# A change to a kernel

A Trainium2 kernel in Tile. Each change is traced through the code before it is run; then its result is given, and at the end why.

## The inputs

From the reference program:

~~~python
D_MODEL = 1024
BATCH = 1
SEQ = 512
DEPTH = 1
HG_WIDTH = D_MODEL // 2
HG_HEAD_DIM = 128
HG_HEADS = HG_WIDTH // HG_HEAD_DIM
ML_WIDTH = D_MODEL - HG_WIDTH
ML_V_DIM = 128
ML_HEADS = ML_WIDTH // ML_V_DIM
ML_QK_DIM = ML_V_DIM // 2
D_MIX = HG_WIDTH + ML_WIDTH
CONV_WIDTH = 4
D_FF = 2816
CHUNK = 64
EPS = 1e-6
SPLIT_SIZES = (HG_WIDTH, HG_WIDTH, HG_WIDTH, HG_WIDTH,
               ML_HEADS * ML_QK_DIM, ML_HEADS * ML_QK_DIM,
               ML_WIDTH, ML_WIDTH,
               ML_HEADS, ML_HEADS)
D_IN = 4 * HG_WIDTH + 2 * ML_HEADS * ML_QK_DIM + 2 * ML_WIDTH + 2 * ML_HEADS
PLE_DIM = 256
FFN_RES_WEIGHT = 0.5
NORM_EPS = 1e-6
Q_BLOCK = 128
MLA_HEADS = 8
MLA_NOPE = 64
MLA_ROPE = 32
MLA_QK = MLA_NOPE + MLA_ROPE
MLA_V = 64
Q_LORA = 384
KV_LORA = 256
ROPE_BASE = 10000.0
SB_HEADS = 8
SB_HEAD_DIM = 64
SB_WIDTH = SB_HEADS * SB_HEAD_DIM
MLA_WIDTH = MLA_HEADS * MLA_V
COL_CQ = Q_LORA
COL_CKV = KV_LORA
COL_KROPE = MLA_ROPE
COL_SB = 3 * SB_WIDTH
def setup_inputs(seed=0):
    out = dict(first_inputs(seed))
    for name, value in second_inputs(seed + 1).items():
        if name != "x":
            out[name + "_2"] = value
    return out
def setup_inputs(seed=0):
    import zlib
    import numpy as np
    out = dict(_drawn_inputs(seed))
    spreads = {}
    factors = {'conv_b': 4.801,
     'ffn1_norm_2': 8.0,
     'mix_norm_2': 8.0,
     'q_latent_norm_2': 8.0,
     'kv_latent_norm_2': 8.0,
     'q_head_norm_2': 8.0,
     'k_head_norm_2': 8.0,
     'ffn2_norm_2': 23.198,
     'ple_norm_2': 64.0,
     'p_2': 2.772,
     'w_ple_gate_2': 4.148,
     'w_ple_proj_2': 2.77}
    for name, (base, spread) in spreads.items():
        noise = np.random.default_rng([zlib.crc32(name.encode()), seed]).standard_normal(out[name].shape)
        drawn = base * np.exp(spread * noise) if base else spread * noise
        out[name] = __import__('jax').numpy.asarray(drawn.astype(out[name].dtype))
    for name, factor in factors.items():
        out[name] = (out[name] * factor).astype(out[name].dtype)
    return out
~~~

## The kernel

This version passes the check below. Parts that the changes do not touch are left out, as marked.

~~~python
import math
from contextlib import ExitStack
import numpy as np
import concourse.bass as bass
import concourse.tile as tile
from concourse import mybir
from concourse._compat import with_exitstack
F32 = mybir.dt.float32
F32R = mybir.dt.float32r
BF16 = mybir.dt.bfloat16
I32 = mybir.dt.int32
AF = mybir.ActivationFunctionType
ALU = mybir.AluOpType
AX = mybir.AxisListType
P = 128
T = 512
NT = T // P
D = 1024
KD = D // P
DFF = 2816
KF = DFF // P
EPS = 1e-6
HALVES = (slice(0, 256), slice(256, 512))
ALL = slice(0, 512)
FIRST = (0, DFF, P, DFF + P)
NM = 4
NF = 6
TWO_PI = 2 * math.pi
TWO_PI_PARTS = (6.28125, 0.0019350051879882812, TWO_PI - 6.28125 - 0.0019350051879882812)
INV_FREQ = np.float32(10000.0) ** (-np.arange(0, 32, 2, dtype=np.float32) / np.float32(32))
# ... lines 31 to 38 left out
def block_kernel(ctx, tc, I, out):
    nc = tc.nc
    PSUM = bass.MemoryType.PSUM
    const = ctx.enter_context(tc.tile_pool(name="const", bufs=1))
    act = ctx.enter_context(tc.tile_pool(name="act", bufs=72))
    wraw = ctx.enter_context(tc.tile_pool(name="wraw", bufs=3))
    whi = ctx.enter_context(tc.tile_pool(name="whi", bufs=4))
    wlo = ctx.enter_context(tc.tile_pool(name="wlo", bufs=4))
    tiny = ctx.enter_context(tc.tile_pool(name="tiny", bufs=2))
    banks = {}
    def psum_pools(**spec):
        if "stack" in banks:
            banks["stack"].close()
        st = banks["stack"] = ExitStack()
        banks["nm"] = spec["m"]
        for tag, n in spec.items():
            banks[tag] = st.enter_context(tc.tile_pool(name="ps" + tag, bufs=n, space=PSUM, reuse_waits="tile"))
    psum_pools(m=NF, x=8 - NF)
    ctx.callback(lambda: banks["stack"].close())
    V, S, G, M = nc.vector, nc.scalar, nc.gpsimd, nc.tensor
    def blocks_(a):
        return a.rearrange("p (c n) -> p c n", n=P)
    group = {"load": None, "ins": [], "name": None}
    after = mybir.DependencyInfo(mybir.DependencyClass.NoSync, mybir.DependencyReason.DATA)
    def table(name):
        ld = S.preload_act_table_set(name).ins
        for i in group["ins"]:
            tc.add_manual_dep(ld, i, after, reason="table")
        group["load"], group["ins"], group["name"] = ld.name, [], name
    def use(name):
        if group["name"] != name:
            table(name)
    def lut(out, in_, func, **kw):
        i = S.activation(out, in_, func, **kw).ins
        tc.add_manual_dep(i, group["load"], after, reason="table")
        group["ins"].append(i.name)
    def in_turn(prev, i):
        if prev is not None:
            tc.add_manual_dep(i.ins, prev, after, reason="turn")
        return i.ins.name
    def A(name, dt=F32, shape=(P, T)):
        return act.tile(list(shape), dt, tag="a", name=name)
    def ps(name):
        return banks["m"].tile([P, T], F32, tag="m", name=name)
    def px(name, tag="x"):
        return banks[tag].tile([P, T], F32, tag=tag, name=name)
    x_in = I["x"].rearrange("a t d -> (a t) d")
    xt = {}
    def load_x(ts, h):
        for t in ts:
            xt[t, h] = A(f"xt{t}{h}")
            nc.sync.dma_start(out=xt[t, h], in_=x_in[t * P:(t + 1) * P, h * T:(h + 1) * T])
    def const_tile(name, shape, dt=F32, value=None):
        t = const.tile(list(shape), dt, name=name)
        if value is not None:
            G.memset(t, value)
        return t
    ident = const_tile("ident", (P, P), value=1.0)
    G.affine_select(out=ident, in_=ident, pattern=[[-1, P]], compare_op=ALU.is_equal, fill=0.0, base=0,
                    channel_multiplier=1)
    ones, eps = const_tile("ones", (P, 1), value=1.0), const_tile("eps", (P, 1), value=EPS)
    rows = {}
    pcols = []
    def load_rows(names, tag, eng):
        prow = A("prow" + tag, F32, (P, P))
        n0 = 0
        for name in names:
            ap = I[name]
            if len(ap.shape) == 3:
                ap = ap.rearrange("a b c -> (a b) c")
            n = ap.shape[0] * ap.shape[1] // P
            eng.dma_start(out=prow[n0:n0 + n, :], in_=ap.rearrange("a (k p) -> (a k) p", p=P))
            rows[name] = (tag, n0)
            n0 += n
        o = px("pcol" + tag)
        M.transpose(o[:, 0:n0], prow[0:n0, :], ident[0:n0, 0:n0])
        pc = const.tile([P, n0], F32, name="pcol" + tag)
        V.tensor_copy(pc, o[:, 0:n0])
        rows[tag] = pc
    def cols(name, k0, n):
        tag, o = rows[name]
        return rows[tag][:, o + k0:o + k0 + n]
    def col(name, i=0, k=0, n=1):
        return cols(name, i * n + k, 1)
# ... lines 123 to 130 left out
    hgain, hg32 = const_tile("hgain", (P, 2)), const_tile("hg32", (P, 2, 32))
    invf, posf = const_tile("invf", (P, 16)), const_tile("posf", (P, NT))
    posi = const_tile("posi", (P, NT), I32)
    rtab = const_tile("rtab", (P, 2, 2, NT, 32))
    lmask = {}
    mpos = mposb.rearrange("p (o n) -> p o n", o=1).to_broadcast([P, NT, P])
    def late_constants():
        load_rows(["norm_post", "ffn1_norm_2", "mix_norm_2", "ffn2_norm_2", "ple_norm_2", "hgrn_norm", "mlstm_norm",
                   "conv_w", "conv_b", "hgrn_lb_logits", "q_latent_norm_2", "kv_latent_norm_2"], "b", nc.gpsimd)
        for i, j in ((0, 0), (1, 2)):
            V.tensor_scalar(gph[:, i * KD:(i + 1) * KD], cols("norm_post", j * KD, KD), 0.5, None, ALU.mult)
        V.tensor_copy(identb, ident)
        ii, jj, xx, gt_ = (A(f"ix{i}", I32, (P, P)) for i in range(4))
        G.iota(ii, pattern=[[0, P]], base=0, channel_multiplier=1)
        G.iota(jj, pattern=[[1, P]], base=0, channel_multiplier=0)
        V.tensor_tensor(xx, ii, jj, ALU.bitwise_xor)
        V.tensor_tensor(gt_, jj, ii, ALU.is_gt)
        for lev in (8, 4, 2, 1, 0):
            mk = const.tile([P, P], I32, name=f"lm{lev}")
            if lev:
                V.scalar_tensor_tensor(mk, xx, 2 * lev, gt_, ALU.is_lt, ALU.mult)
            else:
                V.tensor_tensor(mk, ii, jj, ALU.is_equal)
            lmask[lev] = mk.rearrange("p (o n) -> p o n", o=1).to_broadcast([P, NT, P])
        tmpc = A("tmpc", F32, (P, P))
        V.tensor_tensor(tmpc, jj, ii, ALU.is_gt)
        V.tensor_scalar(nts, tmpc, -1e30, None, ALU.mult)
        V.tensor_scalar(nst, tmpc, 1e30, -1e30, ALU.mult, ALU.add)
        V.tensor_tensor(mposb, ii, jj, ALU.is_gt)
        V.tensor_scalar(mposb, mposb, 1e30, None, ALU.mult)
        V.tensor_tensor(tmpc, ii, jj, ALU.is_ge)
        V.tensor_scalar(ntrir, tmpc, -1.0, None, ALU.mult)
        V.tensor_copy(nonesr, nones)
        V.tensor_copy(identr, ident[:, 0:4])
        G.memset(rst, 1.0)
        G.memset(blocks_(rst)[:, :, 0:1], 0.0)
# ... lines 167 to 170 left out
        for j, name in enumerate(("q_head_norm_2", "k_head_norm_2")):
            nc.gpsimd.dma_start(out=hgain[0:64, j:j + 1], in_=I[name][:, 0:64].rearrange("a p -> p a"))
            nc.gpsimd.dma_start(out=hg32[:, j, :], in_=I[name][:, 64:96].to_broadcast([P, 32]))
        for j in range(16):
            G.memset(invf[:, j:j + 1], float(INV_FREQ[j]))
        nc.gpsimd.dma_start(out=posi, in_=I["positions_2"].rearrange("a (c p) -> p (a c)", p=P))
        V.tensor_copy(posf, posi)
        ang, rn, rni = A("ang", F32, (P, 2, NT, 16)), A("rn", F32, (P, 2, NT, 16)), A("rni", I32, (P, 2, NT, 16))
        for t in range(NT):
            V.tensor_scalar(ang[:, 1, t, :], invf, posf[:, t:t + 1], None, ALU.mult)
# ... lines 181 to 191 left out
        for j in range(2):
            g1, g2 = (hg32[:, j, o:o + 16].rearrange("p (t n) -> p t n", t=1).to_broadcast([P, NT, 16]) for o in (0, 16))
            V.tensor_tensor(rtab[:, j, 0, :, 0:16], ang[:, 0], g1, ALU.mult)
            V.tensor_tensor(rtab[:, j, 0, :, 16:32], ang[:, 0], g2, ALU.mult)
            V.scalar_tensor_tensor(rtab[:, j, 1, :, 0:16], ang[:, 1], -1.0, g2, ALU.mult, ALU.mult)
            V.tensor_tensor(rtab[:, j, 1, :, 16:32], ang[:, 1], g1, ALU.mult)
    def wpiece(src, nk, ncol, name):
        raw = wraw.tile([P, nk, ncol], F32, tag="raw", name=name + "_r", padded_shape=None)
        nc.sync.dma_start(out=raw, in_=src.rearrange("(k p) c -> p k c", p=P))
        hi = whi.tile([P, nk, ncol], F32R, tag="hi", name=name + "_h")
        lo = wlo.tile([P, nk, ncol], F32R, tag="lo", name=name + "_l")
        S.activation(hi, raw, AF.Copy)
        V.tensor_tensor(lo, raw, hi.bitcast(F32), ALU.subtract)
        return [(hi[:, k, :], lo[:, k, :]) for k in range(nk)]
    def wcols(w, nk, c0, name, ncol=P):
        r = []
        for k0 in range(0, nk, KD):
            n = min(KD, nk - k0)
            r += wpiece(w[k0 * P:(k0 + n) * P, c0:c0 + ncol], n, ncol, f"{name}_{k0}")
        return r
    def mm3(o, w, u, first, last):
        M.matmul(o, w[0], u[0], start=first, stop=False)
        M.matmul(o, w[0], u[1], start=False, stop=False)
        issued["last"] = M.matmul(o, w[1], u[0], start=False, stop=last).ins.name
    issued = {}
    def lin_narrow(raw, n, us, R, name):
        ws = whi.tile([P, KD, 2 * n], F32R, tag="hi", name=name + "_h")
# ... lines 219 to 221 left out
        for k in range(KD):
            wide = lambda: M.matmul(o[0:2 * n, :], ws[:, k, :], us[k][0], start=k == 0, stop=k == KD - 1)
            if k == 0:
                wide()
            M.matmul(o[0:n, :], ws[:, k, 0:n], us[k][1], start=False, stop=False)
            if k > 0:
                wide()
        a, b = (A(f"{name}_{i}", shape=(n, T)) for i in range(2))
        V.tensor_tensor(a, o[0:n, :], R[0:n, :], ALU.mult)
        V.tensor_tensor(b, o[n:2 * n, :], R[n:2 * n, :], ALU.mult)
        V.tensor_tensor(a, a, b, ALU.add)
        return a
    def lin(w, c0, us, name):
        if (w.tensor.name, c0) in issued:
            return issued.pop((w.tensor.name, c0))
        n = len(us)
        ws = wcols(w, n, c0, name)
        o = ps(name + "_p")
        for k in range(n):
            mm3(o, ws[k], us[k], k == 0, k == n - 1)
        return o
    def lin_ahead(w, cs, ws, us, name):
        n = len(us)
        os = [ps(f"{name}_{c}_p") for c in cs]
        issued.update({(w.tensor.name, c): o for c, o in zip(cs, os)})
        for sl in HALVES:
            for k in range(n):
                for o, wk in zip(os, ws):
                    mm3(o[:, sl], wk[k], [u[:, sl] for u in us[k]], k == 0, k == n - 1)
                yield
    def split(src, name, g=None, into=None, sl=ALL, turn=None, shape=(P, T)):
        hi, lo = into or (A(name + "_h", F32R, shape), A(name + "_l", F32R, shape))
        h, l = hi[:, sl], lo[:, sl]
        if g is None:
            S.activation(h, src, AF.Copy)
            i = V.tensor_tensor(l, src, h.bitcast(F32), ALU.subtract)
        else:
            S.activation(h, src, AF.Copy, scale=g)
            i = V.scalar_tensor_tensor(l, src, g, h.bitcast(F32), ALU.mult, ALU.subtract)
        if turn is not None:
            turn[0] = in_turn(turn[0], i)
        return hi, lo
    def rsqrt_newton(v, n, name):
        y = tiny.tile([P, n], F32, tag="rs_y", name=name + "_y")
        t = tiny.tile([P, n], F32, tag="rs_t", name=name + "_t")
        yi = y.bitcast(I32)
        V.tensor_scalar(yi, v.bitcast(I32), 1, None, ALU.logical_shift_right)
        V.tensor_scalar(yi, yi, -1.0, float(0x5F3759DF), ALU.mult, ALU.add)
        for _ in range(4):
            V.scalar_tensor_tensor(t, y, -0.5, y, ALU.mult, ALU.mult)
            V.tensor_tensor(t, t, v, ALU.mult)
            V.scalar_tensor_tensor(y, t, 1.5, y, ALU.add, ALU.mult)
        return y
    def colsum(parts, o, blocks=range(NT), behind=None):
        for i, c in enumerate(blocks):
            for j, a in enumerate(parts):
                m = M.matmul(o[:, i:i + 1], a[:, c * P:(c + 1) * P], ones, start=j == 0, stop=j == len(parts) - 1)
                in_turn(behind, m)
    def token_rs(parts, n, name, blocks=range(NT), o=None, behind=None):
        if o is None:
            o = px(name + "_ss")
        nb = len(blocks)
        colsum(parts, o, blocks, behind)
        v, y, t = (tiny.tile([P, nb], F32, tag="rs_" + i, name=f"{name}_{i}") for i in "vyt")
# ... lines 286 to 292 left out
    def spread(r, name, o=None):
        if o is None:
            o = px(name + "_sp")
        for c in range(r.shape[1]):
            M.transpose(o[:, c * P:(c + 1) * P], r[:, c:c + 1].to_broadcast([P, P]), ident)
        return o
    class Squares:
        def __init__(self, n, name):
            self.n, self.name = n, name
            self.parts = [A(name + "_acc"), A(name + "_last")]
        def add(self, src, k, sl=ALL):
            acc, q = self.parts
            if k == 0:
                S.activation(acc[:, sl], src, AF.Square)
            elif k == self.n - 1:
                S.activation(q[:, sl], src, AF.Square)
            else:
                q = A(f"{self.name}_sq{k}_{sl.start}")
                S.activation(q[:, sl], src, AF.Square)
                G.tensor_tensor(acc[:, sl], acc[:, sl], q[:, sl], ALU.add)
    class Normed:
        def __init__(self, g, name):
            self.g, self.name = g, name
            self.us = [(A(f"{name}_u{k}h", F32R), A(f"{name}_u{k}l", F32R)) for k in range(KD)]
            self.sq = Squares(KD, name)
        def chunk(self, x, k, sl=ALL, turn=None):
            split(x[k][:, sl], None, self.g(k), self.us[k], sl, turn)
            self.sq.add(x[k][:, sl], k, sl)
        def factor(self):
            acc, q = self.sq.parts
            V.tensor_tensor(acc, acc, q, ALU.add)
            r = token_rs([acc], D, self.name)
            R = A(self.name + "_R")
            V.tensor_copy(R, spread(r, self.name))
            return self.us, R, r
# ... lines 328 to 341 left out
        def out_half(i):
            for m in last:
                o = ps(f"{name}o{m}{i}_p")[:, 0:256]
                for k in range(n):
                    mm3(o, ws[m][k], [u[:, HALVES[i]] for u in us[k]], k == 0, k == n - 1)
                sq.add(o, m, HALVES[i])
                S.activation(ys[m][:, HALVES[i]], o, AF.Copy, scale=post(m))
        def factor(i):
            r = token_rs(sq.parts, D, f"{name}p{i}", range(2 * i, 2 * i + 2), stats[i][:, 256:])
            spread(r, f"{name}p{i}", stats[i])
# ... lines 352 to 356 left out
        wa = [wcols(w2, KD, c, f"{nx.name}_{c}") for c in cs]
        heads = lin_ahead(w2, cs, wa, nx.us, nx.name)
        turn = [None]
        def put(i):
            turn[0] = in_turn(turn[0], i)
# ... lines 362 to 376 left out
        us, R, _ = nx.factor()
# ... lines 378 to 400 left out
    def lin_tok(w, us, c0, ncol, name, done, group=NT, bank=ps):
# ... lines 402 to 404 left out
        for t0 in range(0, NT, group):
            outs = [bank(f"{name}_{t}")[:, 0:ncol] for t in range(t0, t0 + group)]
            for k0 in range(0, nk, per):
# ... lines 408 to 410 left out
                for j in range(n):
                    k = k0 + j
                    uh, ul = us[k]
                    for t, o in zip(range(t0, t0 + group), outs):
                        b = slice(t * P, (t + 1) * P)
                        M.matmul(o, uh[:, b], ws[k0][j][0], start=k == 0, stop=False)
                        M.matmul(o, ul[:, b], ws[k0][j][0], start=False, stop=False)
# ... lines 418 to 424 left out
    def run(g, n=-1):
        while n:
            n -= 1
            if next(g, g) is g:
                return
    class Fillers:
        def __init__(self, parts):
            self.parts = list(parts)
        def step(self):
            while self.parts:
                if next(self.parts[0][1], self) is not self:
                    return
                self.parts.pop(0)
        def need(self, names):
            while self.parts and (names is None or any(n == p for n in names for p, _ in self.parts)):
                run(self.parts.pop(0)[1])
    def blocks(a, n=P):
        return a.rearrange("p (c n) -> p c n", n=n)
    def causal_av(pd, pa, pb, v, o):
        for c in range(NT):
            M.matmul(o[:, c * P:(c + 1) * P], v[c], pd[:, c * P:(c + 1) * P], start=c == 0, stop=False)
        M.matmul(o[:, P:], v[0], pa[:, 0:3 * P], start=False, stop=False)
        M.matmul(o[:, 2 * P:], v[1], pb[:, 0:2 * P], start=False, stop=False)
        M.matmul(o[:, 3 * P:], v[2], pa[:, 3 * P:], start=False, stop=True)
    def mixer1(x, nx, nxt, ahead):
        w = I["w_mix_in"][0]
        us, R, r = nx.factor()
        lgt = [cols("hgrn_lb_logits", 4 * i, 4) for i in range(2)]
        lt = [const.tile([P, 4], F32, name=f"lbt{i}") for i in range(4)]
# ... lines 454 to 463 left out
        H = 4
        fs, gs, ks, qs, cv, gt, heads, st = ({} for _ in range(8))
        hi_v, mv = [], []
        mix = [None] * 8
        ssq = tiny.tile([P, 8, NT], F32, tag="ssq", name="ssq", bufs=1)
        den = tiny.tile([P, 4, NT], F32, tag="den", name="den", bufs=1)
        def head_in(h, nm):
            c0, to = {"f": (512, fs), "q": (0, qs)}[nm]
            o = lin(w, c0 + h * P, us, f"h{nm}{h}")
            a = to[h] = A(f"{nm}{h}")
            V.tensor_tensor(a, o, R, ALU.mult)
            yield
        def silu(a, name):
            e = A(name + "s")
            lut(e, a, AF.Sigmoid)
            V.tensor_tensor(a, a, e, ALU.mult)
        def gate_in(hs):
            for h in hs:
                f = fs[h]
                lut(f, f, AF.Sigmoid)
                V.tensor_scalar(f, f, omlb[:, h:h + 1], lb[:, h:h + 1], ALU.mult, ALU.add)
                k = ks[h] = A(f"k{h}")
                V.tensor_scalar(k, f, -1.0, 1.0, ALU.mult, ALU.add)
            for h in hs:
                silu(qs[h], f"q{h}")
        def decay(hs):
            for h in hs:
                lut(fs[h], fs[h], AF.Ln)
                g = gs[h] = A(f"G{h}")
                V.tensor_tensor_scan(g, rst, fs[h], 0.0, ALU.mult, ALU.add)
        def conv(i):
            o = lin(w, 2048 + i * P, us, f"mqk{i}")
            c = A(f"cv{i}")
            V.tensor_tensor(c, o, R, ALU.mult)
            y = cv[i] = A(f"cy{i}")
            S.activation(y, c, AF.Identity, scale=col("conv_w", 3, i, 4), bias=col("conv_b", 0, i, 4))
            for j in range(1, 4):
                V.scalar_tensor_tensor(y[:, j:], c[:, :T - j], col("conv_w", 3 - j, i, 4), y[:, j:], ALU.mult, ALU.add)
            yield
        def tok_values(c0, name, vs):
            def done(t, o):
                v = A(f"{name}{t}")
                S.activation(v, o, AF.Copy, scale=r[:, t:t + 1])
                vs.append(v)
            yield from lin_tok(w, us, c0, T, name, done)
        def gates():
            raw = wraw.tile([P, KD, 2, 32], F32, tag="raw", name="gw_r")
# ... lines 511 to 514 left out
            z = lin_narrow(raw.rearrange("p k i c -> p k (i c)"), 64, us, R, "gw")
            li, zf = (A(f"grow{i}", shape=(4, T)) for i in range(2))
            S.activation(li, z[0:4, :], AF.Identity, bias=gbias[0:4, :])
            S.activation(zf, z[32:36, :], AF.Identity, bias=gbias[32:36, :])
            yield
            lf, b, c, mx, em = (A(f"ml{i}", shape=(4, T)) for i in range(5))
            S.activation(lf, zf, AF.Abs)
            lut(lf, lf, AF.Exp, scale=-1.0)
            lut(lf, lf, AF.Ln, bias=1.0)
            V.scalar_tensor_tensor(lf, zf, 0.0, lf, ALU.min, ALU.subtract)
            V.tensor_tensor_scan(b, ones[0:4, :].to_broadcast([4, T]), lf, 0.0, ALU.mult, ALU.add)
            V.tensor_tensor(c, li, b, ALU.subtract)
            V.tensor_tensor_scan(mx, zero[0:4, :].to_broadcast([4, T]), c, 0.0, ALU.add, ALU.max)
            V.tensor_tensor(em, b, mx, ALU.add)
            lut(em, em, AF.Exp, scale=-1.0)
            o = px("gcol")
            for t in range(NT):
                M.transpose(o[:, t * 8:t * 8 + 4], c[:, t * P:(t + 1) * P], ident[0:4, 0:4])
                M.transpose(o[:, t * 8 + 4:t * 8 + 8], em[:, t * P:(t + 1) * P], ident[0:4, 0:4])
            gcol = tiny.tile([P, NT, 8], F32, tag="gcol", name="gcol", bufs=1)
            V.tensor_copy(gcol, o[:, 0:NT * 8].rearrange("p (c n) -> p c n", n=8))
            st["gcol"], st["mx"] = gcol, split(mx, "mx", shape=(4, T))
            yield
        def out_gates(j):
            o = lin(w, (1536 if j < 4 else 3072 - 512) + j * P, us, f"mg{j}")
            gt[j] = A(f"gt{j}")
            V.tensor_tensor(gt[j], o, R, ALU.mult)
            yield
        def hgrn(h):
            g, k, q = gs[h], ks[h], qs[h]
            pd = px(f"pd{h}")
            M.matmul(pd, zerob[:, 0:1].to_broadcast([P, P]), zerob[:, 0:1].to_broadcast([P, T]), start=True, stop=True)
            D = A(f"D{h}")
            lev = 64
            while lev >= 1:
                X = A(f"X{h}_{lev}")
                gv, Xv, kv, qv = (a.rearrange("p (n two b) -> p n two b", two=2, b=lev) for a in (g, X, k, q))
                mid = gv[:, :, 0, lev - 1:lev].to_broadcast([P, T // (2 * lev), lev])
                V.tensor_tensor(Xv[:, :, 0, :], mid, gv[:, :, 0, :], ALU.subtract)
                V.tensor_tensor(Xv[:, :, 1, :], gv[:, :, 1, :], mid, ALU.subtract)
                lut(X, X, AF.Exp)
                V.tensor_tensor(Xv[:, :, 0, :], Xv[:, :, 0, :], kv[:, :, 0, :], ALU.mult)
                V.tensor_tensor(Xv[:, :, 1, :], Xv[:, :, 1, :], qv[:, :, 1, :], ALU.mult)
                if lev >= 16:
                    for n in range(T // (2 * lev)):
                        s0 = n * 2 * lev
                        p0 = s0 % P
                        M.matmul(pd[p0:p0 + lev, s0 + lev:s0 + 2 * lev], X[:, s0:s0 + lev],
                                 X[:, s0 + lev:s0 + 2 * lev], start=True, stop=True)
                    if lev == 16:
                        S.activation(D, pd, AF.Copy)
                else:
                    o = px(f"pl{h}_{lev}")
                    for t in range(NT):
                        b_ = slice(t * P, (t + 1) * P)
                        M.matmul(o[:, b_], X[:, b_], X[:, b_], start=True, stop=True)
                    V.copy_predicated(blocks(D), lmask[lev], blocks(o))
                lev //= 2
                yield
            o = px(f"pl{h}_0")
            for t in range(NT):
                b_ = slice(t * P, (t + 1) * P)
                M.matmul(o[:, b_], k[:, b_], q[:, b_], start=True, stop=True)
            V.copy_predicated(blocks(D), lmask[0], blocks(o))
            yield
            kh, qh = A(f"kh{h}"), A(f"qh{h}")
            end = blocks(g)[:, :, P - 1:P]
            V.tensor_tensor(blocks(kh), end.to_broadcast([P, NT, P]), blocks(g), ALU.subtract)
            lut(kh, kh, AF.Exp)
            V.tensor_tensor(kh, kh, k, ALU.mult)
            lut(qh, g, AF.Exp)
            V.tensor_tensor(qh, qh, q, ALU.mult)
            ge = tiny.tile([P, NT], F32, tag="ge", name=f"ge{h}")
            lut(ge.rearrange("p (c o) -> p c o", o=1), end, AF.Exp)
            qx = A(f"qx{h}")
            V.tensor_scalar(qx[:, 0:P], qh[:, 2 * P:3 * P], ge[:, 1:2], None, ALU.mult)
            V.tensor_scalar(qx[:, 2 * P:3 * P], qh[:, 3 * P:4 * P], ge[:, 2:3], None, ALU.mult)
            V.tensor_scalar(qx[:, P:2 * P], qx[:, 2 * P:3 * P], ge[:, 1:2], None, ALU.mult)
            oa, ob = px(f"oa{h}"), px(f"ob{h}")
            M.matmul(oa[:, 0:P], kh[:, 0:P], qh[:, P:2 * P], start=True, stop=True)
            M.matmul(oa[:, P:3 * P], kh[:, 0:P], qx[:, 0:2 * P], start=True, stop=True)
            M.matmul(oa[:, 3 * P:], kh[:, 2 * P:3 * P], qh[:, 3 * P:], start=True, stop=True)
            M.matmul(ob[:, 0:P], kh[:, P:2 * P], qh[:, 2 * P:3 * P], start=True, stop=True)
            M.matmul(ob[:, P:2 * P], kh[:, P:2 * P], qx[:, 2 * P:3 * P], start=True, stop=True)
            sa, sb = A(f"sa{h}"), A(f"sb{h}", shape=(P, 2 * P))
            S.activation(sa, oa, AF.Copy)
            S.activation(sb, ob[:, 0:2 * P], AF.Copy)
            yield
            need(["hi"])
            o = px(f"ho{h}")
            causal_av(D, sa, sb, [v[:, h * P:(h + 1) * P] for v in hi_v], o)
            yield from finish_head(h, o)
        def finish_head(j, o, ws=None):
# ... lines 608 to 611 left out
            yield
            oc = px(f"hss{j}")
            colsum([sq], oc)
            if ws is not None:
                colsum([ws], oc[:, NT:])
                V.tensor_copy(den[:, j - 4, :], oc[:, NT:2 * NT])
# ... lines 618 to 620 left out
        def hgrn_factor(hs):
            n = len(hs) * NT
            v = tiny.tile([P, n], F32, tag="vv", name=f"vv{hs[0]}")
            V.tensor_scalar(v, ssq[:, hs[0]:hs[0] + len(hs)].rearrange("p h c -> p (h c)"), 1.0 / P, EPS, ALU.mult,
                            ALU.add)
            return rsqrt_newton(v, n, f"hn{hs[0]}")
        def mlstm_factor(hs):
            n = len(hs) * NT
            d = tiny.tile([P, n], F32, tag="md", name=f"md{hs[0]}")
            v = tiny.tile([P, n], F32, tag="mv", name=f"mvv{hs[0]}")
# ... lines 631 to 636 left out
            V.tensor_tensor(v, d, d, ALU.mult)
            V.tensor_tensor(v, v, ssq[:, 4 + hs[0]:4 + hs[0] + len(hs)].rearrange("p h c -> p (h c)"), ALU.mult)
            V.tensor_scalar(v, v, 1.0 / P, EPS, ALU.mult, ALU.add)
            y = rsqrt_newton(v, n, f"mn{hs[0]}")
            V.tensor_tensor(y, y, d, ALU.mult)
            return y
        def gate_head(j, rt):
            sp = spread(rt, f"hsp{j}")
            gn = col("hgrn_norm", 0, j) if j < 4 else col("mlstm_norm", 0, j - 4)
            V.scalar_tensor_tensor(heads[j], heads[j], gn, sp, ALU.mult, ALU.mult)
            V.tensor_tensor(heads[j], heads[j], gt[j], ALU.mult)
            mix[j] = split(heads[j], f"mix{j}")
        def mlstm(h):
            gcol, mx = st["gcol"], st["mx"]
            q = cv[h // 2][64 * (h % 2):64 * (h % 2) + 64, :]
            k = cv[2 + h // 2][64 * (h % 2):64 * (h % 2) + 64, :]
            om = px(f"om{h}")
            for i in range(2):
                M.matmul(om, identr[0:4, h:h + 1].to_broadcast([4, P]), mx[i], start=i == 0, stop=i == 1)
            wd, wa, wb = A(f"wd{h}"), A(f"wa{h}"), A(f"wb{h}", shape=(P, 2 * P))
            V.tensor_tensor(blocks(wd), blocks(om), mpos, ALU.add)
            for t in range(NT):
                lut(wd[:, t * P:(t + 1) * P], wd[:, t * P:(t + 1) * P], AF.Exp, scale=-1.0,
                             bias=gcol[:, t, h:h + 1])
            lut(wa[:, 0:3 * P], om[:, P:], AF.Exp, scale=-1.0, bias=gcol[:, 0, h:h + 1])
            lut(wa[:, 3 * P:], om[:, 3 * P:], AF.Exp, scale=-1.0, bias=gcol[:, 2, h:h + 1])
            lut(wb, om[:, 2 * P:], AF.Exp, scale=-1.0, bias=gcol[:, 1, h:h + 1])
            yield
            od, oa, ob = px(f"sd{h}"), px(f"sa{h}"), px(f"sb{h}")
            for t in range(NT):
                b_ = slice(t * P, (t + 1) * P)
                M.matmul(od[:, b_], k[:, b_], q[:, b_], start=True, stop=True)
            M.matmul(oa[:, 0:3 * P], k[:, 0:P], q[:, P:], start=True, stop=True)
            M.matmul(oa[:, 3 * P:], k[:, 2 * P:3 * P], q[:, 3 * P:], start=True, stop=True)
            M.matmul(ob[:, 0:2 * P], k[:, P:2 * P], q[:, 2 * P:], start=True, stop=True)
            V.scalar_tensor_tensor(wd, od, 0.125, wd, ALU.mult, ALU.mult)
            V.scalar_tensor_tensor(wa, oa, 0.125, wa, ALU.mult, ALU.mult)
            V.scalar_tensor_tensor(wb, ob[:, 0:2 * P], 0.125, wb, ALU.mult, ALU.mult)
            ws = A(f"ws{h}")
            G.tensor_copy(ws[:, 0:P], wd[:, 0:P])
            G.tensor_tensor(ws[:, P:], wd[:, P:], wa[:, 0:3 * P], ALU.add)
            G.tensor_tensor(ws[:, 2 * P:], ws[:, 2 * P:], wb, ALU.add)
            G.tensor_tensor(ws[:, 3 * P:], ws[:, 3 * P:], wa[:, 3 * P:], ALU.add)
            yield
            need(["mv"])
            o = px(f"mo{h}")
            causal_av(wd, wa, wb, [v[:, h * P:(h + 1) * P] for v in mv], o)
            yield from finish_head(4 + h, o, ws)
        def sigma(hs):
            need([f"{c}{h}" for h in hs for c in "fq"])
            use(SIG)
            gate_in(hs)
            use(EXP)
            decay(hs)
        def conv_silu(i):
            need([f"cv{i}"])
            use(SIG)
            silu(cv[i], f"cv{i}")
        def gate_sigma(js):
            need([f"og{j}" for j in js])
            use(SIG)
            for j in js:
                if j < 4:
                    silu(gt[j], f"gt{j}")
                else:
                    lut(gt[j], gt[j], AF.Sigmoid)
        def gated(js):
            for j in js:
                while j not in ended:
                    head(j)
            rt = hgrn_factor(js) if js[0] < 4 else mlstm_factor([j - 4 for j in js])
            for i, j in enumerate(js):
                gate_head(j, rt[:, i * NT:(i + 1) * NT])
        parts = {f"{c}{h}": head_in(h, c) for h in range(4) for c in "fq"}
        parts.update({f"cv{i}": conv(i) for i in range(4)})
        parts.update({f"og{j}": out_gates(j) for j in range(8)})
        parts.update(hi=tok_values(1024, "hi", hi_v), mv=tok_values(2560, "mv", mv), gates=gates())
        L = Fillers([(n, parts[n]) for n in ORDER1.split()])
        need = L.need
        SIG, EXP = "sigmoid_and_others", "natural_log_exp_and_others"
        done, ended = set(), set()
        def once(name, f):
            if name not in done:
                done.add(name)
                f()
        gens = {}
        def head(c):
            if c not in gens:
                gens[c] = hgrn(c) if c < 4 else mlstm(c - 4)
                if c < 4:
                    once(f"d{c}", lambda: sigma([c]))
                else:
                    for i in (0, 1, 2, 3):
                        once(f"c{i}", lambda: conv_silu(i))
                    need(["gates"])
                use(EXP)
            run(gens[c], 1)
        need(["q2"])
        psum_pools(m=NM, x=8 - NM)
        for c in STEPS1:
            if c == ".":
                L.step()
            elif c.isdigit():
                head(int(c))
            elif c in "abcd":
                once("d" + "0123"["abcd".index(c)], lambda: sigma(["abcd".index(c)]))
            elif c in "efgh":
                i = "efgh".index(c)
                once(f"c{i}", lambda: conv_silu(i))
            elif c in "ABCDEFGH":
                j = "ABCDEFGH".index(c)
                once(f"s{j}", lambda: gate_sigma([j]))
            elif c in "wxyz":
                j = 2 * "wxyz".index(c)
                for k in (j, j + 1):
                    once(f"s{k}", lambda: gate_sigma([k]))
                gated((j, j + 1))
            elif c == "P":
                once("P", lambda: psum_pools(m=NF, x=8 - NF))
        L.need(None)
        assert all(m is not None for m in mix)
        once("P", lambda: psum_pools(m=NF, x=8 - NF))
        table("sqrt_and_others")
        return out_post(x, I["w_mix_out"][0], mix, lambda k: col("norm_post", 1, k, KD), 3, nxt, ahead, "m1")
    def mixer2(x, nx, nxt):
        psum_pools(m=NM, x=8 - NM)
        w = I["w_in_2"][0]
        us, R, r = nx.factor()
        sqk, sv, osb, pair, mpair, gate = {}, [], [None] * 4, {}, {}, {}
        bc = lambda a, n: a.rearrange("p (t o) -> p t o", o=1).to_broadcast([P, NT, n])
        def sb_qk(j):
            o = lin(w, 672 + j * P, us, f"sb{j}")
            a = A(f"sqk{j}")
            lo, up = slice(0, 64), slice(64, P)
            s0, s1 = (A(f"sqk{j}{i}", F32R) for i in range(2))
            if j < 4:
# ... lines 773 to 787 left out
        def sb_v():
            def done(t, o):
                a = A(f"sv{t}")
                S.activation(a, o, AF.Copy, scale=r[:, t:t + 1])
                sv.append(a)
            yield from lin_tok(w, us, 672 + 1024, T, "sv", done)
        def gate_in(i, m):
            o = lin(w, 2208 + i * D + m * P, us, f"gt{i}{m}")
            gate[i, m] = A(f"gate{i}{m}")
            V.tensor_tensor(gate[i, m], o, R, ALU.mult)
            yield
        def gate_sigma(i):
            Y.need([f"g{i}{m}" for m in range(KD)])
            use(SIG)
            for m in range(KD):
                lut(gate[i, m], gate[i, m], AF.Sigmoid)
        def sb(h):
            q, k, ql = sqk[h // 2][h % 2], sqk[4 + h // 2][h % 2], sqk[h // 2][2][h % 2]
            width = (4 * P, 3 * P, 3 * P)
            def parts(a):
                return [a[0], a[1], a[2][:, P:], a[2][:, 0:P]]
            zb = [px(f"z{i}{h}") for i in range(3)]
            for c, z in ((0, zb[0]), (2, zb[2][:, 2 * P:]), (3, zb[2][:, 0:2 * P]), (1, zb[1][:, 0:3 * P])):
                t0, b = min(c, 2) * P, slice(c * P, (c + 1) * P)
# ... lines 812 to 824 left out
            def exact(l, name, into=None):
                hi, lo = into or (A(f"{name}{j}{h}", F32R, (P, l.shape[1])) for j in "hl")
                S.activation(hi, l, AF.Copy)
                V.tensor_tensor(lo, l, hi.bitcast(F32), ALU.subtract)
                return hi, lo
# ... lines 830 to 853 left out
            yield
        def av_pair(o, v, ps_, g):
            for c in range(NT):
                for i in (g, g + 1):
                    M.matmul(o[64 * (i - g):64 * (i - g) + 64, c * P:], v(c, i), ps_[i][c], start=c == 0,
                             stop=c == NT - 1)
        lat = {}
        def latent(c0, n, gname, name):
# ... lines 862 to 871 left out
            r2, v = (tiny.tile([P, NT], F32, tag=f"{name}t{i}", name=f"{name}t{i}", bufs=1) for i in range(2))
# ... lines 873 to 876 left out
            tl = tiny.tile([P, NT], F32, tag=name + "tl", name=name + "tl", bufs=1)
# ... lines 878 to 880 left out
        kr, krr, ksq = (tiny.tile([P, NT, 32], F32, tag=f"kr{i}", name=f"kr{i}", bufs=1) for i in range(3))
        krs = tiny.tile([P, NT], F32, tag="krs", name="krs", bufs=1)
        def rope(src, j, t, nh, name):
            a, b = (tiny.tile([P, nh, 32], F32, tag=f"rp{i}", name=f"{name}{i}") for i in range(2))
            tc_ = rtab[:, j, 0, t].rearrange("p (o n) -> p o n", o=1)
            ts_ = rtab[:, j, 1, t].rearrange("p (o n) -> p o n", o=1)
            V.tensor_tensor(a, src, tc_.to_broadcast([P, nh, 32]), ALU.mult)
            V.tensor_tensor(b[:, :, 0:16], src[:, :, 16:32], ts_[:, :, 0:16].to_broadcast([P, nh, 16]), ALU.mult)
            V.tensor_tensor(b[:, :, 16:32], src[:, :, 0:16], ts_[:, :, 16:32].to_broadcast([P, nh, 16]), ALU.mult)
            return a, b
        def key_rope():
            raw = wraw.tile([P, KD, 32], F32, tag="raw", name="kr_r")
# ... lines 893 to 905 left out
        ssk = tiny.tile([P, 2, NT, 8], F32, tag="ssk", name="ssk", bufs=1)
        qt, kt, vt = {}, {}, []
        def q_up(c):
            def done(t, o):
                a, sq = A(f"qt{c}{t}", shape=(P, 384)), A(f"qsq{c}{t}", shape=(P, 384))
                S.activation(a, o, AF.Copy)
                S.activation(sq, o, AF.Square)
                V.tensor_reduce(ssk[:, 0, t, 4 * c:4 * c + 4], sq.rearrange("p (h d) -> p h d", d=96), AX.X, ALU.add)
                qv = a.rearrange("p (h d) -> p h d", d=96)
                a_, b_ = rope(qv[:, :, 64:96], 0, t, 4, f"qro{c}{t}")
                V.tensor_tensor(qv[:, :, 64:96], a_, b_, ALU.add)
                qt[c, t] = a
            yield from lin_tok(I["w_q_up_2"][0], lat["cq"][0], c * 384, 384, f"qup{c}", done, 2)
        def kv_up(c):
            ckv, tkv = lat["ckv"]
            def done(t, o):
                a, sq = A(f"kt{c}{t}", shape=(P, 384)), A(f"ksq{c}{t}", shape=(P, 256))
                if c == 0:
                    vt.append(A(f"vt{t}"))
                ov = o.rearrange("p (h d) -> p h d", d=128)
                S.activation(a.rearrange("p (h d) -> p h d", d=96)[:, :, 0:64], ov[:, :, 0:64], AF.Copy)
                S.activation(sq.rearrange("p (h d) -> p h d", d=64), ov[:, :, 0:64], AF.Square)
                S.activation(vt[t][:, c * 256:(c + 1) * 256].rearrange("p (h d) -> p h d", d=64), ov[:, :, 64:128],
                             AF.Copy, scale=tkv[:, t:t + 1])
                V.tensor_reduce(ssk[:, 1, t, 4 * c:4 * c + 4], sq.rearrange("p (h d) -> p h d", d=64), AX.X, ALU.add)
                kt[c, t] = a
            yield from lin_tok(I["w_kv_up_2"][0], ckv, c * T, T, f"kvup{c}", done, 2)
        sc, tk = (tiny.tile([P, NT, 8], F32, tag=f"sck{i}", name=f"sck{i}", bufs=1) for i in range(2))
        qT, kT, msum, omla = {}, {}, {}, [None] * 4
        def head_factor(i, tl):
            hs = tiny.tile([P, NT, 8], F32, tag=f"hs{i}", name=f"hs{i}", bufs=1)
            t2 = tiny.tile([P, NT], F32, tag=f"ht{i}", name=f"ht{i}", bufs=1)
            V.tensor_tensor(t2, tl, tl, ALU.mult)
            V.tensor_tensor(hs, ssk[:, i], bc(t2, 8), ALU.mult)
            if i == 1:
                V.tensor_tensor(hs, hs, bc(krs, 8), ALU.add)
            hsf = hs.rearrange("p t h -> p (t h)")
            V.tensor_scalar(hsf, hsf, 1.0 / 96, EPS, ALU.mult, ALU.add)
            return rsqrt_newton(hsf, 32, f"hr{i}").rearrange("p (t h) -> p t h", h=8)
        def q_scales():
            tq = lat["cq"][1]
            V.tensor_tensor(sc, head_factor(0, tq), bc(tq, 8), ALU.mult)
            V.tensor_scalar(sc, sc, 96.0 ** -0.5, None, ALU.mult)
# ... lines 949 to 961 left out
        def mla(h):
# ... lines 963 to 970 left out
            if h % 2 == 0:
                msum[h // 2] = tiny.tile([P, NT, 2], F32, tag="sums", name=f"sums{h}")
            sums = msum[h // 2][:, :, h % 2]
            es = [None] * NT
            for i, ts in enumerate(((3,), (2, 0), (1,))):
# ... lines 976 to 983 left out
                for t in ts:
                    o, e = es[t]
                    mx = tiny.tile([P, 2], F32, tag="mx", name=f"mx{h}{t}", bufs=4)
# ... lines 987 to 1005 left out
            if h ^ 1 in mpair:
# ... lines 1007 to 1009 left out
                rc = tiny.tile([P, NT, 2], F32, tag="rc", name=f"rc{h}")
# ... lines 1011 to 1020 left out
            yield
        def branch(i, m, wb, u):
            o = lin(wb, m * P, u, f"br{i}{m}")
            V.tensor_tensor(gate[i, m], gate[i, m], o, ALU.mult)
        def sb_branch(m):
            once("s", lambda: gate_sigma(1))
            for h in range(8):
                run(heads[h])
            branch(1, m, I["w_branch_sb_2"][0], osb)
            yield
        SIG, LN, EXP = "sigmoid_and_others", "natural_log_exp_and_others", "exp_and_others"
        parts = {f"qk{j}": sb_qk(j) for j in range(8)}
        parts.update(sv=sb_v(), cq=latent(0, 3, "q_latent_norm_2", "cq"), ckv=latent(384, 2, "kv_latent_norm_2", "ckv"),
                     kr=key_rope(), qu0=q_up(0), qu1=q_up(1), ku0=kv_up(0), ku1=kv_up(1))
        parts.update({f"g{i}{m}": gate_in(i, m) for i in range(2) for m in range(KD)})
        parts.update({f"b{m}": sb_branch(m) for m in range(KD)})
        X, Y = (Fillers([(n, parts[n]) for n in o.split()]) for o in (ORDER2X, ORDER2Y))
        done = set()
        def once(name, f):
            if name not in done:
                done.add(name)
                f()
        def q_ready():
            X.need(["qu0", "qu1"])
            q_scales()
        def k_ready():
            X.need(["ku0", "ku1", "kr"])
            k_scales()
        def mla_banks():
            X.need(None)
            for h in range(8):
                run(heads[h])
            psum_pools(m=2, s=3, t=2, o=1)
# ... lines 1054 to 1105 left out
            def project(t, o):
                proj.append(A(f"pj{c}{t}"))
                V.tensor_copy(proj[t], o)
            def gated(t, o):
                a = A(f"sg{c}{t}")
                lut(a, o, AF.Sigmoid, scale=rs[0][:, t:t + 1])
                o = px(f"xo{c}{t}")
                for k in range(4):
                    M.transpose(o[:, k * P:(k + 1) * P], x[4 * c + k][:, t * P:(t + 1) * P], ident)
                V.tensor_tensor(a, a, proj[t], ALU.mult)
                V.tensor_tensor(a, a, o, ALU.add)
                nc.sync.dma_start(out=out[t * P:(t + 1) * P, c * T:(c + 1) * T], in_=a)
# ... lines 1118 to 1162 left out
_INS = ['x', 'norm_pre', 'norm_post', 'ffn1_w_in', 'ffn1_w_out', 'w_mix_in', 'conv_w', 'conv_b', 'mlstm_gate_bias',
# ... lines 1164 to 1167 left out
_OUTS = [((1, 512, 1024), 'float32')]
def build(shapes):
# ... lines 1170 to 1174 left out
    for name in _INS:
        shape, dtype = shapes[name]
        args[name] = nc.dram_tensor(f"in_{name}_dram", shape, _mybir.dt.from_np(dtype), kind="ExternalInput").ap()
    out = nc.dram_tensor("out_0_dram", _OUTS[0][0], _mybir.dt.float32, kind="ExternalOutput").ap()
# ... lines 1179 to 1181 left out
def kernel(**inputs):
    import numpy as _np
    from concourse.bass_utils import run_bass_kernel_spmd as _run
    arrays = {name: _np.ascontiguousarray(inputs[name]) for name in _INS}
    nc = build({name: (a.shape, a.dtype) for name, a in arrays.items()})
    r = _run(nc, [{f"in_{name}_dram": a for name, a in arrays.items()}], core_ids=[0])
    return r.results[0]["out_0_dram"]
~~~

## The check

Each version is built for the chip and then run in the instruction-level simulator with its race detector on. The run must end, and the outputs must be finite and agree with the reference within bounds. A version can fail by a data race, a semaphore race, a deadlock, NaN or inf, wrong values, a read of memory that it has not written, or a refusal by the build. The simulator fills memory that was never written with NaN and refuses most reads of bytes that still belong to an earlier tile. Tile gives a tile its slot at its first write; tiles of one tag take their slots in the order in which the code first writes them, while other ready work may be reordered; a deadlock over slots is found when the kernel is built.

## Change 1, to the kernel above

~~~diff
--- before.py
+++ after.py
@@ -540,6 +540,10 @@
             gt[j] = A(f"gt{j}")
             V.tensor_tensor(gt[j], o, R, ALU.mult)
             yield
+        def diagonal(o, a, b):
+            for n in range(T // 32):
+                p0, b_ = 32 * n % P, slice(32 * n, 32 * n + 32)
+                M.matmul(o[p0:p0 + 32, b_], a[:, b_], b[:, b_], start=True, stop=True)
         def hgrn(h):
             g, k, q = gs[h], ks[h], qs[h]
             pd = px(f"pd{h}")
@@ -565,16 +569,12 @@
                         S.activation(D, pd, AF.Copy)
                 else:
                     o = px(f"pl{h}_{lev}")
-                    for t in range(NT):
-                        b_ = slice(t * P, (t + 1) * P)
-                        M.matmul(o[:, b_], X[:, b_], X[:, b_], start=True, stop=True)
+                    diagonal(o, X, X)
                     V.copy_predicated(blocks(D), lmask[lev], blocks(o))
                 lev //= 2
                 yield
             o = px(f"pl{h}_0")
-            for t in range(NT):
-                b_ = slice(t * P, (t + 1) * P)
-                M.matmul(o[:, b_], k[:, b_], q[:, b_], start=True, stop=True)
+            diagonal(o, k, q)
             V.copy_predicated(blocks(D), lmask[0], blocks(o))
             yield
             kh, qh = A(f"kh{h}"), A(f"qh{h}")
@@ -646,6 +646,20 @@
             V.scalar_tensor_tensor(heads[j], heads[j], gn, sp, ALU.mult, ALU.mult)
             V.tensor_tensor(heads[j], heads[j], gt[j], ALU.mult)
             mix[j] = split(heads[j], f"mix{j}")
+        weights, scored = {}, set()
+        def scores(g):
+            o = {(h, i): px(f"s{i}{h}") for i in "dab" for h in (g, g + 1)}
+            b_ = lambda c, n=1: slice(c * P, (c + n) * P)
+            for i, ks, ps_, qs_ in [("d", b_(t), b_(t), b_(t)) for t in range(NT)] + [
+                    ("a", b_(0), b_(0, 3), b_(1, 3)), ("a", b_(2), b_(3), b_(3)), ("b", b_(1), b_(0, 2), b_(2, 2))]:
+                for h in (g, g + 1):
+                    q, k = weights[h][:2]
+                    M.matmul(o[h, i][:, ps_], k[:, ks], q[:, qs_], start=True, stop=True)
+            for i, n, j in (("d", 4, 2), ("a", 4, 3), ("b", 2, 4)):
+                for h in (g, g + 1):
+                    w_ = weights[h][j]
+                    V.scalar_tensor_tensor(w_, o[h, i][:, 0:n * P], 0.125, w_, ALU.mult, ALU.mult)
+            scored.update((g, g + 1))
         def mlstm(h):
             gcol, mx = st["gcol"], st["mx"]
             q = cv[h // 2][64 * (h % 2):64 * (h % 2) + 64, :]
@@ -661,23 +675,18 @@
             lut(wa[:, 0:3 * P], om[:, P:], AF.Exp, scale=-1.0, bias=gcol[:, 0, h:h + 1])
             lut(wa[:, 3 * P:], om[:, 3 * P:], AF.Exp, scale=-1.0, bias=gcol[:, 2, h:h + 1])
             lut(wb, om[:, 2 * P:], AF.Exp, scale=-1.0, bias=gcol[:, 1, h:h + 1])
-            yield
-            od, oa, ob = px(f"sd{h}"), px(f"sa{h}"), px(f"sb{h}")
-            for t in range(NT):
-                b_ = slice(t * P, (t + 1) * P)
-                M.matmul(od[:, b_], k[:, b_], q[:, b_], start=True, stop=True)
-            M.matmul(oa[:, 0:3 * P], k[:, 0:P], q[:, P:], start=True, stop=True)
-            M.matmul(oa[:, 3 * P:], k[:, 2 * P:3 * P], q[:, 3 * P:], start=True, stop=True)
-            M.matmul(ob[:, 0:2 * P], k[:, P:2 * P], q[:, 2 * P:], start=True, stop=True)
-            V.scalar_tensor_tensor(wd, od, 0.125, wd, ALU.mult, ALU.mult)
-            V.scalar_tensor_tensor(wa, oa, 0.125, wa, ALU.mult, ALU.mult)
-            V.scalar_tensor_tensor(wb, ob[:, 0:2 * P], 0.125, wb, ALU.mult, ALU.mult)
+            weights[h] = q, k, wd, wa, wb
+            yield
+            if h ^ 1 in weights:
+                scores(h & ~1)
+            yield
+            while h not in scored:
+                head(4 + (h ^ 1))
             ws = A(f"ws{h}")
             G.tensor_copy(ws[:, 0:P], wd[:, 0:P])
             G.tensor_tensor(ws[:, P:], wd[:, P:], wa[:, 0:3 * P], ALU.add)
             G.tensor_tensor(ws[:, 2 * P:], ws[:, 2 * P:], wb, ALU.add)
             G.tensor_tensor(ws[:, 3 * P:], ws[:, 3 * P:], wa[:, 3 * P:], ALU.add)
-            yield
             need(["mv"])
             o = px(f"mo{h}")
             causal_av(wd, wa, wb, [v[:, h * P:(h + 1) * P] for v in mv], o)
~~~

### Trace

1. The hunks in order.
 - New helper `diagonal(o, a, b)`: 16 matmuls on `o[p0:p0 + 32, b_]`, with `p0 = 32 * n % P` and columns `32n:32n+32`.
 - hgrn levels 8, 4, 2, 1: the four 128x128 matmuls into `pl{h}_{lev}` become `diagonal(o, X, X)`. The `copy_predicated` line stays.
 - hgrn level 0: the same replacement with `k`, `q` into `pl{h}_0`.
 - New `weights`, `scored` and `scores(g)`: six `px` tiles (tag "x") for two heads, matmuls alternating between the heads, then six vector ops.
 - `mlstm`: its own score matmuls go, `weights[h]` is stored, `scores` is called when the partner is present, a `while h not in scored` loop is added, and one yield moves.

2. Trips of `diagonal`. n=0 writes partitions 0:32, columns 0:32. n=1 writes 32:64 and 32:64, n=3 writes 96:128 and 96:128. n=4 gives p0=0, columns 128:160. n=15 gives p0=96, columns 480:512. Each lhsT slice is [128, 32] and each rhs slice [128, 32], so the output is 32x32. The output starts at 0/32/64/96, which are the column tile positions that the Trainium skill's TensorE page allows. The shapes are legal.

3. Can these 16 matmuls collide or clear each other? They all contract over 128 partitions, so no differing row tiles are involved. `start=True` clears written-bits on bank x quadrant but not data, as the Trainium skill's PSUM page says. Each group is one matmul, so nothing accumulates later onto a cleared bit. That closes it.

4. Do the blocks cover what the masks select? For lev=8 the mask is `xx < 16` and j > i, so i and j share a 16-wide block, which lies inside one 32-wide block. Levels 4, 2, 1 are narrower and level 0 is i == j. Rows are indexed by `a`'s columns and columns by `b`'s, as before. Every selected element is therefore computed, with the same operands as before. The selected values are right.

5. What does the consumer read? The line is `V.copy_predicated(blocks(D), lmask[lev], blocks(o))`, where `blocks(o)` is the whole [128, 4, 128] tile, or 128 x 512 fp32. The removed matmuls wrote `o[:, b_]` for t=0..3, that is all 128 x 512. The new ones write 16 x 32 x 32 = 16384 of 65536 elements. In columns 0:32 only partitions 0:32 are written, while partitions 32:128 of those columns are not. Three quarters of the operand has no writer under the name `pl{h}_8`.

6. Does anything else write the rest? The tile comes from `px(f"pl{h}_{lev}")` and no memset or zero matmul follows it. By contrast `pd` gets `M.matmul(pd, zerob..., zerob..., start=True, stop=True)` over all 512 columns before its partial blocks, since `S.activation(D, pd, AF.Copy)` reads it whole. No such line exists for `pl`. The bank behind the tile is one of the tag "x" slots, used before by tiles such as the statistics or `gcol`, or it has never been touched.

7. Does the predicate excuse the read? The mask decides which elements are written to `D`; the instruction's source access pattern still names all of `o`, so the engine streams those elements from PSUM. Numerically the unselected ones would be dropped, so the values in `D` would come out right. The check, however, refuses a read of bytes that still belong to an earlier tile. The Trainium skill does not say that a predicated copy skips source reads. The operand covers foreign bytes from the first call, lev=8 of the first hgrn head, and again at 4, 2, 1, 0.

8. Slots in `scores`: `psum_pools(m=NM, x=8 - NM)` gives 4 "x" banks, while six tiles are asked for. First writes are d(g), d(g+1), a(g), a(g+1), b(g), b(g+1). b(g) needs a bank that an earlier tile frees, for example that of d(g), whose last reader is `V.scalar_tensor_tensor(w_, o[h, "d"]...)`. That op comes later in the code but depends only on d's matmuls and `wd`, none of which depends on b. It is ready work and may go first, so the slot frees. With 2 banks (after "P") a(g) would wait on d(g) or d(g+1) in the same manner. No cycle is found.

9. Row tiles: even `h` takes partitions 0:64 of `cv`, odd `h` takes 64:128, and the matmuls alternate. Different row tiles into one bank would be a conflict, but `o[h, i]` is a separate tile per head, hence a separate live bank. A bank of d(g) reused by b(g) is guarded by the release wait. Closed by the key `(h, i)`.

10. Slices. "d": `k[:, b_(t)]`, `q[:, b_(t)]`. "a": k block 0 with q `b_(1, 3)` into 0:384, and k block 2 with q block 3 into `b_(3)`. "b": k block 1 with q `b_(2, 2)` into 0:256. These equal the removed lines. The vector ops read 4P, 4P and 2P columns, all written. Tuple indices 2, 3, 4 are wd, wa, wb, and `wb` has width 2P, so the shapes match.

11. Generator order. Suppose head 4 goes first: step one stores `weights[0]`, step two finds no partner, step three loops `head(5)`. The first call stores `weights[1]`, the second runs `scores(0)`, and the loop ends. If 5 had already started, 4's step two does the scoring. A generator is never re-entered, because the second member to reach step two always scores. `ws` is then built after the scaled weights. The loop closes.

12. The tags "a" and "x" gain no larger shapes. `wd`, `wa`, `wb` of a pair may live longer, yet 72 slots hold them; STEPS1 is not printed, so no exact peak can be formed.

13. Weighing: the mLSTM part holds in slots, banks, values and control flow. The certain fault on every schedule is in the hgrn part: `copy_predicated` reads a whole PSUM tile of which a quarter was written. It would be met at the first head's level 8. The remaining doubt is whether the simulator tests only the elements chosen by the mask; if so, the values are right and the run passes. The forecast is a refused read of bytes this tile never wrote.

Verdict before the run: it reads memory that it has not written, or goes out of bounds (chance of passing: 17 in 100).

### Result

The version read memory that it had not written, or went out of bounds.

~~~text
RuntimeError: Attempt to read data for psum tensor pl0_8_3580 (id: 90) accessed memory that's potentially conflicting with
  - f1_sp_530 (line 84, id: 23)
  - f1p0_2748 (line 84, id: 72)
  - m1_ss_3261 (line 84, id: 80)
~~~

## Trying a fix

Steps 5 to 7 found it: `copy_predicated` reads all of `pl0_8_3580` (id 90), while `diagonal` writes a quarter; the unwritten bytes still belong to ids 23, 72 and 80, allocated at line 84, in `px`. Filling inside `diagonal` cures all five levels, as `pd` does.

~~~diff
--- before.py
+++ after.py
@@ -542,4 +542,5 @@
             yield
         def diagonal(o, a, b):
+            M.matmul(o, zerob[:, 0:1].to_broadcast([P, P]), zerob[:, 0:1].to_broadcast([P, T]), start=True, stop=True)
             for n in range(T // 32):
                 p0, b_ = 32 * n % P, slice(32 * n, 32 * n + 32)
~~~

The zero matmul owns and fills all 128 x 512 elements before the 16 blocks overwrite theirs, so levels 8, 4, 2, 1 and 0 read only written bytes. `start=True` on the blocks clears bits, not data, and `pd` already uses this pattern. No tile is added, so slot counts stay. The main risk is a fault that the refusal hid in `scores`, where six tiles share four or two banks; its order and slices look sound. Chance of passing: 86 in 100.

The patched version gave wrong values.

~~~text
output 0 (1, 512, 1024): relative error 4.018e-01 (under 2e-2 is asked for); farthest at (0, 3, 417): 149.4517364501953 for -544.2529907226562
~~~

### A second try, on top of the first

The refused read is gone; the first try held, and a fault that it hid now shows. The relative error of 4.018e-01, farthest at (0, 3, 417), names no line. The likely cause is the guard `if h ^ 1 in weights:`. Let `mlstm(0)` and `mlstm(1)` each take their first step: both store `weights`. Head 0's second step calls `scores(0)`; head 1's second step still finds `weights[0]` and calls it again. The in-place products scale `wd`, `wa` and `wb` twice, by the square of 0.125 times the score. Step 11 of the trace missed this order. `STEPS1` is not printed, so that it occurs is likely, not shown. Scoring must happen once per pair in any order; the guard where both heads decide is the place to test `scored`.

~~~diff
--- before.py
+++ after.py
@@ -679,5 +679,5 @@
             weights[h] = q, k, wd, wa, wb
             yield
-            if h ^ 1 in weights:
+            if h not in scored and h ^ 1 in weights:
                 scores(h & ~1)
             yield
~~~

`scores` marks both heads, so the second caller skips it, and each weight gets one factor. If neither head has scored, the `while` still drives the partner to its second step, where the test holds; no generator is re-entered. Fewer tiles are asked for than before, so slots gain room. The remaining doubt is that `STEPS1` never interleaves the pair this way, and the wrong values then have another source. Chance of passing: 88 in 100.

The patched version passed the check.

The run confirms the patch: adding `h not in scored` alone turned wrong values into a pass, so the doubled `scores` call, a guess at the unprinted `STEPS1`, did occur. The first try's "its order and slices look sound" is false for the order. Both faults are cured, though not on a chip, where the patched version was not run. The fill gives up part of the saving of the hgrn part: at each of five levels one matmul over all 512 columns is added to the 16 block matmuls. The pairing in `scores` is kept.

## Why change 1 failed

First fault: a source operand is judged over its whole extent, whatever the mask selects. The rule comes from the check and the message. In the kernel before the change, four 128 x 128 matmuls covered all 512 columns of each `pl` tile.

Second fault: an in-place product, such as `V.scalar_tensor_tensor(w_, ..., w_, ALU.mult, ALU.mult)`, must run once for each tile, so a helper that either of two generators may call, with a yield between storing its entry and looking for the partner's, needs a test that the work is still undone. Partner presence in `weights` is no such test, because entries are never removed. The rule follows from the code. Before the change each `mlstm` generator scaled its own `wd`, `wa` and `wb` in its own step, so no second caller existed.

On a chip, likely only the checker objects to the first fault (not run). The masks for levels 8, 4, 2, 1 and 0 are zero outside the 32-wide blocks, so the stale elements are not selected. The doubled product is in the program itself, whatever runs it.

The trace in hindsight. The forecast was right on the refused read. Steps 5 to 7 decided it; step 13 kept a doubt whether the mask excuses the read, and the result settles that the check does not excuse it. Step 11 is false where it closes the generator order: `if h ^ 1 in weights:` followed by `scores(h & ~1)` does not test `scored`. Step 13 repeats this when it says that the mLSTM part holds in values and control flow, and its remark that the values are right and the run passes, should the mask count, is false for the same reason. The first try's run gave wrong values, and the patched version, which differs from it only in that guard, passed. `STEPS1` is not printed, but these two runs show that some pair did reach the order. Step 12 rested on it too and formed no peak. The slot and row-tile reasoning of steps 8 and 9 recounts correctly, and the passing run agrees with it.

To carry over. When matmuls into a PSUM tile shrink to diagonal blocks, compare the written rectangles with the full source operand of each later read, a predicated copy included; this check does not let the mask excuse unwritten elements. When two generators share an in-place step, try every interleaving and test that the step runs once.
